# A change to a kernel

A Trainium2 kernel in raw Bass. Each change is traced through the code before it is run; then its result is given, and at the end why.

## The inputs

From the reference program:

~~~python
D_MODEL = 1024
BATCH = 1
SEQ = 256
DEPTH = 2
N_MIXERS = 4
GROUP_WIDTH = D_MODEL // N_MIXERS
HEADS = 4
HEAD_DIM = GROUP_WIDTH // HEADS
CONV_WIDTH = 3
SGU_CHUNK = 128
GLA_KEY_DIM = HEAD_DIM // 2
GLA_GATE_RANK = 16
GLA_GATE_NORMALIZER = 16.0
LA_CHUNK = 16
D_FF = 2816
N_EXPERTS = 8
TOP_K = 2
D_FF_EXPERT = 3584
N_MOD = 6
N_DENSE_LAYERS = (DEPTH + 1) // 2
N_MOE_LAYERS = DEPTH // 2
EPS = 1e-6
PROJ_SIZES = (
    GROUP_WIDTH, GROUP_WIDTH, GROUP_WIDTH,
    GROUP_WIDTH, GROUP_WIDTH,
    HEADS * GLA_KEY_DIM, HEADS * GLA_KEY_DIM, GROUP_WIDTH,
    GLA_GATE_RANK, GROUP_WIDTH,
    GROUP_WIDTH, GROUP_WIDTH, GROUP_WIDTH, GROUP_WIDTH,
)
IN_PROJ_WIDTH = sum(PROJ_SIZES)
N_EVEN = (DEPTH + 1) // 2
N_ODD = DEPTH // 2
RMS_EPS = 1e-6
GDN_HEADS = 4
GDN_DK = 128
GDN_DV = 128
GDN_QK_W = GDN_HEADS * GDN_DK
GDN_V_W = GDN_HEADS * GDN_DV
GDN_CONV = 4
GDN_CHUNK = 64
POOL_WINDOWS = (2, 4, 8, 16)
POOL_GROUPS = len(POOL_WINDOWS)
POOL_GROUP_W = 128
ATT_DH = 128
def setup_inputs(seed=0):
    out = dict(first_inputs(seed))
    for name, value in second_inputs(seed + 1).items():
        if name != "x":
            out[name + "_2"] = value
    return out
def setup_inputs(seed=0):
    import zlib
    import numpy as np
    out = dict(_drawn_inputs(seed))
    spreads = {}
    factors = {'norm_mix_g': 2.978,
     'norm_ffn_g': 3.814,
     'final_norm_g': 2.713,
     'sgu_norm_g': 8.0,
     'sgu_b': 8.0,
     'gla_b_gate': 6.918,
     'gla_norm_g': 8.0,
     'hgrn_lower_bounds': 5.284,
     'hgrn_norm_g': 8.0,
     'ada_b_2': 3.76,
     'norm_mix_2': 8.0,
     'norm_ffn_2': 6.972,
     'gdn_norm_2': 8.0,
     'pool_scale_2': 2.834,
     'att_q_norm_2': 8.0,
     'att_k_norm_2': 21.583,
     'ffn_conv_b_2': 26.535}
    for name, (base, spread) in spreads.items():
        noise = np.random.default_rng([zlib.crc32(name.encode()), seed]).standard_normal(out[name].shape)
        drawn = base * np.exp(spread * noise) if base else spread * noise
        out[name] = jnp.asarray(drawn.astype(out[name].dtype))
    for name, factor in factors.items():
        out[name] = (out[name] * factor).astype(out[name].dtype)
    return out
~~~

## The kernel

This version passes the check below. Parts that the changes do not touch are left out, as marked.

~~~python
from contextlib import ExitStack
import concourse.bass as bass
import numpy as np
from concourse import mybir
F32 = mybir.dt.float32
F32R = mybir.dt.float32r
ALU = mybir.AluOpType
ACT = mybir.ActivationFunctionType
AX = mybir.AxisListType.X
P = 128
D = 1024
KD = D // P
T = 256
NT = T // P
EPS = 1e-6
SLOT = 2048
COLS = 256
RING = 6
MODS = 6 * KD
MOD_SLOTS = MODS * P // COLS
MOD_GROUP = 3
D_FF = 2816
D_FFE = 3584
EXPERTS = 8
DENSE_CHUNKS = D_FF // COLS
# ... lines 26 to 46 left out
        self.sem, self.names, self.count = sem, names.split(), 0
# ... lines 48 to 53 left out
def ffn_slots(first, chunks):
# ... lines 55 to 58 left out
    return up, down, first, first + 3 * chunks - 1
def slot_order(text):
    order = [int(i) if i.isdigit() else i for i in text.split()]
    assert [i for i in order if i != "m"] == list(range(FIRST_PE))
    return order
FIRST_PE = 12 + D // COLS
# ... lines 65 to 72 left out
def stream_plan(plan):
    at, place = 0, {}
    def put(name, n):
        nonlocal at
        place[name] = at
        at += n
    for n, kind in enumerate(plan):
# ... lines 80 to 85 left out
        if not kind.startswith("first"):
            put(f"out{n}", D // COLS)
        put(f"ffn{n}", 3 * (MOE_CHUNKS if kind == "first1" else DENSE_CHUNKS))
    place["end"] = at
    for n in range(len(plan)):
        put(f"mod{n}", (KD, MOD_SLOTS, 0, MOD_SLOTS)[n])
    place["all"] = at
    return place
# ... lines 94 to 126 left out
    at, out = 0, {}
# ... lines 128 to 131 left out
def build_program(nc, x_in, cond_in, params_in, consts_in, stream_in, out, plan=PLAN):
    place = stream_plan(plan)
    total_slots = place["end"]
# ... lines 135 to 137 left out
    with ExitStack() as ctx:
        def sb(name, shape):
            return ctx.enter_context(nc.sbuf_tensor(name, shape, F32))
        def sem(name):
            return ctx.enter_context(nc.semaphore(name))
        def steps(name, names):
            return Steps(sem(name), names)
        work_n = 16888
        shapes = {"ring": [P, RING, SLOT], "yT": [P, KD, T], "proj": [P, 12, 2, T], "ff_hid": [P, 4, T],
                  "work": [P, work_n], "hT": [P, KD, T],
                  "h_heads": [P, NT * 4 * P + 5 * T]}
        rounded = {}
        with ExitStack() as same_place:
            for name, shape in shapes.items():
                rounded[name] = same_place.enter_context(nc.sbuf_tensor(name + "_rounded", shape, F32R))
        ring = sb("ring", shapes["ring"])
        yT = sb("yT", shapes["yT"])
# ... lines 155 to 166 stand in the diff
        flag = ctx.enter_context(nc.sbuf_tensor("flag", [P, 1], mybir.dt.int32))
        mod = sb("mod", [P, 4 * MODS])
        rstd = sb("rstd", [P, T])
        gain = sb("gain", [P, KD])
        lbs = sb("lbs", [P, 2, 2, 2])
        lbw = sb("lbw", [P, 5, 2])
        ff_silu = sb("ff_silu", [P, 4, T])
        ff_mid = sb("ff_mid", [P, 4, T])
# ... lines 175 to 177 left out
        def bank(i, a=0, b=512):
            if i in banks:
                return banks[i][:, a:b]
            two, half = (mid, i - 2) if i < 4 else (pair, i - 6)
            return two[:, 512 * half + a:512 * half + b]
# ... lines 183 to 190 left out
        def take(n):
            taken[0] += n
            assert taken[0] <= work_n, taken[0]
# ... lines 194 to 213 left out
        gku_tok, hku_tok = h_heads[:, NT * 4 * P + 4 * T:], take(2 * T)
        glow = hk[:, 0, 0:T]
        h_scores = h_heads[:, 0:NT * 4 * P].rearrange("p (t n) -> p t n", t=NT)
        h_osq, h_orn = (h_heads[:, NT * 4 * P + a * 2 * T:NT * 4 * P + (a + 1) * 2 * T] for a in range(2))
# ... lines 218 to 221 left out
        g_osq = ff_hid[:, 0:2, :].rearrange("p a t -> p (a t)")
        g_orn = ff_hid[:, 2:4, :].rearrange("p a t -> p (a t)")
# ... lines 224 to 243 left out
        up_high = [[work_r[:, moe_n + (2 * u + half) * SLOT:moe_n + (2 * u + half + 1) * SLOT] for half in range(2)]
                   for u in range(2)]
        down_high = [work_r[:, moe_n + (4 + u) * SLOT:moe_n + (5 + u) * SLOT] for u in range(2)]
        assert moe_n + 6 * SLOT <= work_n
# ... lines 248 to 266 left out
        poolb = [ff_hid[:, :, :], pflat[:, 5120:6144].rearrange("p (n t) -> p n t", n=4)]
# ... lines 268 to 271 left out
        MT = [half.rearrange("p (t n) -> p t n", t=NT)
              for half in (ff_silu[:, :, :].rearrange("p a t -> p (a t)"), h_heads[:, 0:4 * T])]
# ... lines 274 to 280 left out
        qraw, qsq, qrn = (buf[:, :, :].rearrange("p a t -> p (a t)").rearrange("p (a n) -> p a n", a=2)
                          for buf in (ff_silu, ff_mid, ff_hid))
# ... lines 283 to 289 left out
        att_high = [work_r[:, taken[0] + a * SLOT:taken[0] + (a + 1) * SLOT] for a in range(4)]
        att_x_high = rounded["hT"]
        att_x_low = rounded["h_heads"][:, 0:KD * T].rearrange("p (k t) -> p k t", k=KD)
        assert taken[0] + 4 * SLOT <= work_n
        mod_at = work_n - MOD_SLOTS * COLS - MOD_GROUP * SLOT
        mod_ring = work[:, mod_at:mod_at + MOD_GROUP * SLOT].rearrange("p (b n) -> p b n", b=MOD_GROUP)
        later_cond = work[:, work_n - D:work_n]
        lead_ring = work[:, 0:KD * SLOT].rearrange("p (k n) -> p k n", k=KD)
        assert mod_at >= moe_n, (mod_at, moe_n)
# ... lines 299 to 305 stand in the diff
        first_params, params_here = sem("first_params"), sem("params_here")
        ones_here, consts_here, late_consts = sem("ones_here"), sem("consts_here"), sem("late_consts")
        early_params, early_consts = param_at["conv_w"][0], const_at["lower_expert"][0]
        cond_here, cond_act = sem("cond_here"), steps("cond_act", "cond")
        mod_here = [sem(f"mod_here{b}") for b in range(MOD_GROUP)]
        lead_here = [sem(f"lead_here{k}") for k in range(KD)]
# ... lines 312 to 318 left out
        norm_vec = steps("norm_vec", "gain " + " ".join(f"s{k}" for k in range(KD)))
        shift_act = steps("shift_act", " ".join(f"h{k}" for k in range(KD)))
        proj_act = steps("proj_act", "p")
        ffn_half = sem("ffn_half")
        high_act = steps("high_act", "h")
# ... lines 324 to 329 stand in the diff
        ffn_conv = sem("ffn_conv")
        zero_pool = steps("zero_pool", "zero")
        lb_vec = steps("lb_vec", "max d sum inv lb om")
        lb_act = steps("lb_act", "exp")
        glow_pe = steps("glow_pe", "glow z")
# ... lines 335 to 352 left out
        moe_vec = steps("moe_vec", "copy max neg " + " ".join(f"gt{t} eq{t} low{t} sum{t} rk{t}" for t in range(NT)) +
# ... lines 354 to 356 left out
        for r, (here, used) in enumerate(((weights_here, weights_used), (again_here, sem("again_used")))):
            passes.append(dict(
# ... lines 359 to 370 left out
                hid_low=sem(f"moe_hid_low{r}"),
# ... lines 372 to 391 left out
        gdn_pool = steps("gdn_pool", "w2 w4 w8 w16 count less")
# ... lines 393 to 398 left out
        def slot_k(n):
            return ring[:, n % RING, :].rearrange("p (k n) -> p k n", k=KD)
        def down_k(n):
            return ring[:, n % RING, :].rearrange("p (j n) -> p j n", j=2)
        def ff_slot(first, c):
            return first if isinstance(c, int) and c == 0 else first - 1 + 3 * c
        def ff_down(first, c, chunks):
# ... lines 406 to 413 stand in the diff
            visit(1, 1)
            with eng.Fori(1, chunks // 2) as i:
                for u in range(2):
                    visit(2 * i + u, u)
            if chunks % 2:
                visit(chunks - 1, 0)
        def chunks_of(kind):
            return 0 if kind == "first1" else DENSE_CHUNKS
# ... lines 422 to 426 left out
        for kind in plan:
            mid_before.append(total)
            total += 2 * chunks_of(kind) if kind in ("even", "odd") else 0
        conv_before = [2 * DENSE_CHUNKS * sum(k in ("even", "odd") for k in plan[:n]) for n in range(len(plan))]
        proj_before = [sum({"first0": 12, "first1": 12, "even": 10, "odd": 0}[k] for k in plan[:n])
# ... lines 432 to 437 left out
        def slot_at(n, s):
            return place[f"in{n}"] + (PE_AT[plan[n]][s] if plan[n].startswith("first") else s)
        def out_bank(n, s):
            return bank(s)
        def out_released(n, s):
            return (place[f"in{n}"] + 12 if plan[n].startswith("first") else place[f"out{n}"]) + s + 1
# ... lines 444 to 452 left out
        def norm_gain(n, which):
# ... lines 454 to 458 left out
            return param(("norm_mix_2", "norm_ffn_2")[which], {"even": 0, "odd": 1}[kind], 2)
        moe_first = place[f"ffn{plan.index('first1')}"] if "first1" in plan else 0
# ... lines 461 to 478 left out
        def is_first(e, c=0):
            return isinstance(e, int) and e == 0 and c in (0, 1)
        def is_last(e, c=EXPERT_CHUNKS - 1):
            return isinstance(e, int) and e == EXPERTS - 1 and c == EXPERT_CHUNKS - 1
# ... lines 483 to 487 left out
        def _(sp):
            sp.wait_ge(lead_here[5], 16)
            def load(first, end):
# ... lines 491 to 493 left out
                for n in list(range(first, lo)):
                    if n >= RING:
                        sp.wait_ge(weights_used, n - RING + 1)
                    sp.dma_start(ring[:, n % RING, :], stream_in[n]).then_inc(weights_here[n % RING], 16)
                if hi > lo:
                    with sp.Fori(lo // RING, hi // RING) as i:
                        for r in range(RING):
                            sp.wait_ge(weights_used, (i - 1) * RING + r + 1)
                            sp.dma_start(ring[:, r, :],
                                         stream_in[bass.ds(i * RING + r, 1)].rearrange("a p n -> p (a n)"))\
                              .then_inc(weights_here[r], 16)
                for n in range(hi, end):
                    sp.wait_ge(weights_used, n - RING + 1)
                    sp.dma_start(ring[:, n % RING, :], stream_in[n]).then_inc(weights_here[n % RING], 16)
            def load_mixers(n):
                kind, start = plan[n], place[f"in{n}"]
                order, (m, part) = SLOT_ORDER[kind], MOD_IN[kind]
                for i in range(len(order) + RING):
                    at, before = start + i, i - RING
                    if before < 0:
                        if at >= RING:
                            sp.wait_ge(weights_used, at - RING + 1)
                    elif order[before] == "m":
                        sp.wait_ge(mod_part, parts_before(m) + part + MOD_AT[kind].index(before) + 1)
                    else:
                        sp.wait_ge(weights_used, start + order[before] + 1)
                    sp.dma_start(ring[:, at % RING, :], stream_in[at]).then_inc(weights_here[at % RING], 16)
                return start + len(order) + RING
            if "first1" in plan:
                moe_end = moe_first + 3 * MOE_CHUNKS
                load(load_mixers(0), place["in1"])
                load(load_mixers(1), moe_end)
                with sp.If(more_tokens(sp)):
                    sp.wait_ge(weights_used, moe_end)
                    for n in range(RING):
                        sp.dma_start(ring[:, (moe_first + n) % RING, :], stream_in[moe_first + n])\
                          .then_inc(again_here[(moe_first + n) % RING], 16)
                    with sp.Fori(1, 3 * MOE_CHUNKS // RING) as i:
                        for r in range(RING):
                            sp.wait_ge(passes[1]["used"], (i - 1) * RING + r + 1)
                            sp.dma_start(ring[:, (moe_first + r) % RING, :],
# ... lines 535 to 544 left out
        @block.gpsimd
        def _(pool):
            def first_mixers(l):
                n = firsts[l]
                if l == 0:
                    pool.wait_ge(consts_here, 16)
# ... lines 551 to 556 stand in the diff
                pool.memset(gqe, 0.0).then_inc(*zero_pool.step("zero"))
                pool.tensor_tensor(sgu_w, param("sgu_w", LAYER[plan[firsts[l]]], 2).rearrange("p (h t) -> p h t", h=HEADS),
                                   const("upto").unsqueeze(1).to_broadcast([P, HEADS, P]), ALU.mult)\
                    .then_inc(*sgu_pool.step("w"))
                for m, slot, values in (("h", HI, h_values), ("g", AV, g_values)):
# ... lines 562 to 567 left out
            def even_mixers(n):
# ... lines 569 to 586 left out
                for g in range(4):
                    d = poolb[g % 2][:, g, :]
                    last = pool.tensor_tensor(d, d, poolx[:, g, :], ALU.subtract)
                last.then_inc(*gdn_pool.step("less"))
            def feed_forward(n):
                first, before = place[f"ffn{n}"] + 2, dense_before[n] * SPLITS
# ... lines 593 to 606 stand in the diff
                elif kind == "even":
                    even_mixers(n)
                if kind != "first1":
                    feed_forward(n)
        @block.scalar
        def _(act):
            act.dma_start(params[:, 0:early_params], params_in[:, 0:early_params]).then_inc(first_params, 16)
            act.dma_start(consts[:, 0:P], consts_in[:, 0:P]).then_inc(ones_here, 16)
            act.dma_start(cond[:, :], cond_in[0]).then_inc(cond_here, 16)
            for k in range(KD):
                act.dma_start(lead_ring[:, k, :], stream_in[place["mod0"] + k]).then_inc(lead_here[k], 16)
# ... lines 618 to 626 left out
            act.activation(cond[:, :], cond[:, :], ACT.Silu).then_inc(*cond_act.step("cond"))
            def attention_high(n, s):
                at = place[f"in{n}"] + s
                act.wait_ge(weights_here[at % RING], 16 * (at // RING + 1))
                if s >= 4:
                    act.wait_ge(weights_used, at - 3)
                elif s == 0:
                    act.wait_ge(mod_part, parts_before(n + 1))
                act.activation(att_high[s % 4], ring[:, at % RING, :], ACT.Copy).then_inc(*att_high_act.step("w"))
            def norm(n, which):
# ... lines 637 to 643 left out
                first_high = range(3 if plan[n] == "odd" and which == 0 else 0)
# ... lines 645 to 647 left out
                act.activation(rstd[:, :], bank(4, 0, T), ACT.Sqrt, bias=EPS, scale=1.0 / D)\
# ... lines 649 to 654 left out
                for k in range(KD):
                    act.wait_ge(*norm_vec.at(f"s{k}", u))
                    o = att_x_high if plan[n] == "odd" and which == 0 else hT
# ... lines 658 to 661 left out
            def condition(row):
                act.wait_ge(cond_here, 16 * (cond_act.count + 1))
                act.activation(row, row, ACT.Silu).then_inc(*cond_act.step("cond"))
            def load_modulation(m, group, blocks=range(MOD_GROUP)):
                act.wait_ge(mod_part, group * MOD_GROUP + (parts_before(m) - MOD_GROUP + blocks[-1] + 1))
                for b in blocks:
                    act.dma_start(mod_ring[:, b, :],
                                  stream_in[bass.ds(group * MOD_GROUP + (place[f"mod{m}"] + b), 1)]
                                  .rearrange("a p n -> p (a n)")).then_inc(mod_here[b], 16)
            def evacuate(n, slots, places=4):
                for s in slots:
                    act.wait_ge(weights_used, place[f"in{n}"] + s + 1)
                    act.activation(proj[:, s, :, :], bank(s % places).rearrange("p (a t) -> p a t", a=2), ACT.Copy)\
# ... lines 675 to 683 left out
            def first_mixers(l):
                n = firsts[l]
                act.wait_ge(*glow_pe.at("glow", l))
                act.activation(glow[0:16, :], bank(4, 0, T)[0:16, :], ACT.Copy).then_inc(*gla_act.step("glow"))
# ... lines 688 to 710 left out
                act.activation(gku_tok, bank(5, 0, T), ACT.Copy).then_inc(*la_act.step("kug"))
                evacuate(n, [HG], 2)
                act.wait_ge(*la_pe.at("trh", l))
                act.activation(hku_tok, bank(5), ACT.Copy).then_inc(*la_act.step("kuh"))
# ... lines 715 to 741 left out
            def experts(r):
                m, base = passes[r], (moe_first, 0)[r]
# ... lines 744 to 749 left out
                def high(half, s, e, i, u):
                    act.wait_ge(m["here"][(moe_first + s + half) % RING],
                                e * (16 * EXPERT_ROUNDS) + i * 16 + 16 * ((base + s + half) // RING + 1))
                    act.activation(up_high[u][half], ring[:, (moe_first + s + half) % RING, :], ACT.Copy)\
                       .then_inc(m["up_high"], 1)
# ... lines 755 to 764 left out
                def visit(e):
                    def step(i, u, c):
# ... lines 767 to 769 left out
                        if not is_first(e, c):
                            act.wait_ge(m["used"], g * 3 + (base - 1))
                        act.activation(ff_hid_r[:, u, :], bank(4 + u, 0, T), ACT.Copy).then_inc(m["hid_t"], 1)
                        if two_on:
                            high(0, 3 * u + 5, e, i, u)
                        if c == EXPERT_CHUNKS - 1:
                            if not is_first(e):
                                act.wait_ge(m["scattered"], 2 * e)
                            act.wait_ge(m["hid_low"], g + 1)
                            act.activation(put_back, bank(4 + u, T, 2 * T), ACT.Copy).then_inc(m["backs"], 1)
# ... lines 780 to 787 left out
                        if c == EXPERT_CHUNKS - 1:
                            act.wait_ge(m["used"], base + 3 * MOE_CHUNKS if is_last(e) else g * 3 + (base + 5))
# ... lines 790 to 803 left out
            def even_mixers(n):
# ... lines 805 to 830 left out
                for m in range(8):
                    last = act.activation(vb[:, m * P:m * P + P], pair[:, m * P:m * P + P], ACT.Copy,
                                          scale=beta[:, m:m + 1])
                last.then_inc(*gdn_act.step("vb"))
                for l in range(1, LEVELS):
                    for t in range(NT):
                        act.wait_ge(*gdn_pe.at(f"y{l}{t}", 0))
                        act.activation(Y[:, t, :], bank(t), ACT.Copy).then_inc(*gdn_act.step(f"y{l}{t}"))
                act.wait_ge(*gdn_pe.at("pool", 0))
                for g in range(4):
                    last = act.activation(yT[:, 4 + g, :], pair[:, g * T:g * T + T], ACT.Copy,
# ... lines 842 to 844 left out
                act.activation(vnew[:, 0, :], bank(4), ACT.Copy).then_inc(*gdn_act.step("vn0"))
                act.wait_ge(*gdn_pe.at("w", 0))
                act.activation(wTn, bank(5), ACT.Copy, scale=-1.0).then_inc(*gdn_act.step("w"))
                act.wait_ge(*gdn_pe.at("s1", 0))
                act.activation(S1, bank(4), ACT.Copy).then_inc(*gdn_act.step("S1"))
                act.wait_ge(*gdn_pe.at("v1", 0))
                act.activation(vnew[:, 1, :], bank(5), ACT.Copy).then_inc(*gdn_act.step("vn1"))
# ... lines 852 to 858 left out
            def odd_mixers(n):
# ... lines 860 to 866 left out
                def unit_turned(u):
# ... lines 868 to 872 left out
                    last = act.activation(probT[:, u % 2, 0:a, :], bank(4, 0, a * P).rearrange("p (n m) -> p n m", n=a),
                                          ACT.Copy)
                    if blocks > 4:
                        last = act.activation(probT[:, u % 2, 4:6, :],
                                              bank(5, 0, 2 * P).rearrange("p (n m) -> p n m", n=2), ACT.Copy)
                    last.then_inc(*att_act["turned"].step("turned"))
                def unit_out(u):
                    act.wait_ge(*att_pe["out"].at("out", u))
                    act.activation(yT[:, u // 2, u % 2 * P:u % 2 * P + P], bank(3, 0, P), ACT.Copy)\
                       .then_inc(*att_act["out"].step("out"))
                for hp in range(5):
                    for s in range(9):
                        if hp * 9 + s + 3 < 36:
                            attention_high(n, hp * 9 + s + 3)
                        if hp < 4:
                            at, g, j = place[f"in{n}"] + hp * 9 + s, s // 3, s % 3
                            q = hp * 6 + g * 2 + j
                            act.wait_ge(weights_used, at + 1)
                            if j < 2:
                                if q >= 2:
                                    act.wait_ge(*att_vec["qk"].at("qk", q - 2))
                                act.activation(qraw[:, q % 2, :], bank((hp * 9 + s) % 2), ACT.Copy)
                                act.activation(qsq[:, q % 2, :], bank((hp * 9 + s) % 2), ACT.Square)\
                                   .then_inc(*att_act["sq"].step("sq"))
                            else:
                                if hp >= 2 and g == 0:
                                    act.wait_ge(*att_pe["out"].at("out", 4 * (hp - 1) - 1))
                                act.activation(vtok[:, hp % 2, g, :, :],
                                               bank((hp * 9 + s) % 2).rearrange("p (t d) -> p t d", t=2), ACT.Copy)\
# ... lines 902 to 908 left out
                        if hp >= 1 and s >= 2 and s % 2 == 0:
                            unit_out(4 * (hp - 1) + s // 2 - 1)
                        if hp < 4 and s % 3 < 2:
                            act.wait_ge(*att_pe["ms"].at("ms", q))
                            act.activation(qrn[:, q % 2, :], bank(2), ACT.Sqrt, bias=EPS, scale=1.0 / P)\
# ... lines 914 to 921 stand in the diff
                        if c >= 2:
                            act.wait_ge(weights_used, first + 3 * (c - 1) + w)
# ... lines 924 to 930 stand in the diff
                def visit(c, odd):
                    final = isinstance(c, int) and c == DENSE_CHUNKS - 1
                    if plan[n] == "even" and isinstance(c, int) and c < 2:
                        (load_condition if c == 0 else condition)(later_cond)
                    if n == 0 and final:
                        act.wait_ge(mod_part, parts_before(2))
                        load_condition(cond[:, :])
                    if n + 1 < len(plan) and not isinstance(c, int):
                        load_modulation(n + 1, c - 2)
                    if not final:
                        high(c, odd, 0)
                    if isinstance(c, int) and c == 0:
                        high(c, odd, 1)
# ... lines 944 to 949 stand in the diff
                    for j in range(2):
                        t = base + 2 * c + j
                        b = 2 * odd + j
                        if not isinstance(c, int) or c >= 2:
                            act.wait_ge(ffn_hid, t - 3)
                        if kind in ("even", "odd"):
# ... lines 956 to 958 left out
                        if j == 0:
                            act.wait_ge(ffn_half, base // 2 + c + 1)
                        else:
                            act.wait_ge(weights_used, ff_slot(first, c) + 2)
# ... lines 963 to 982 left out
        def _(pe):
            def mm(o, a, b, start=True, stop=True):
                return pe.matmul(o, lhsT=a, rhs=b, start=start, stop=stop, skip_group_check=True)
            def arrive(at, i=None):
                rounds = at // RING + 1
                pe.wait_ge(weights_here[at % RING], 16 * rounds if i is None else i * 16 + 16 * rounds)
            def product(at, to, src, token_major=False, ready=None, used=1):
                arrive(at)
# ... lines 991 to 999 left out
                last.then_inc(weights_used, used)
            def out_part(n, s, t, ks, first, last):
                at = place[f"out{n}"] + s
                if first and t == 0:
                    arrive(at)
# ... lines 1005 to 1034 left out
            def within_chunks(l, m):
                if m == "g":
                    for tt, b in ((0, 4), (1, 6)):
                        mm(bank(b).rearrange("p (h t) -> p h t", h=4), gk[:, 0, tt * P:tt * P + P],
                           gq[:, :, tt * P:tt * P + P]).then_inc(*la_pe.step(("sa", "sb")[tt] + m))
                    return
                for half, b in ((0, 4), (1, 6)):
                    step, r = ("sa", "sb")[half], slice(64 * half, 64 * half + 64)
# ... lines 1043 to 1265 left out
            def odd_mixers(n):
                first = place[f"in{n}"]
                def project_split(s, to, token_major):
                    pe.wait_ge(*att_low_vec.at("w", s))
                    high, low = (w.rearrange("p (k n) -> p k n", k=KD)
# ... lines 1271 to 1279 left out
                    last.then_inc(weights_used, 1)
# ... lines 1281 to 1338 left out
            def late_out(n, s):
                if plan[n] == "even":
# ... lines 1341 to 1344 left out
                    last.then_inc(weights_used, 1)
# ... lines 1346 to 1378 left out
            def experts(r):
                m, base = passes[r], (moe_first, 0)[r]
                def gather(e):
                    pe.wait_ge(m["picks"], e + 1)
                    if isinstance(e, int) and e == 0:
# ... lines 1384 to 1387 left out
                    elif not (isinstance(e, int) and e == 1):
# ... lines 1389 to 1394 left out
                def up(half, s, g, u):
                    pe.wait_ge(m["up_low"], 2 * g + (half + 1))
                    low, high = (w.rearrange("p (k n) -> p k n", k=4)
                                 for w in (ring_r[:, (moe_first + s + half) % RING, :], up_high[u][half]))
                    for k in range(4):
                        d = 4 * half + k
                        mm(bank(2 + u), gathered_high[:, d, :], high[:, k, :], half == 0 and k == 0, False)
                        mm(bank(2 + u), gathered_high[:, d, :], low[:, k, :], False, False)
                        last = mm(bank(2 + u), gathered_low[:, d, :], high[:, k, :], False, half == 1 and k == 3)
# ... lines 1404 to 1416 left out
                def visit(e):
                    def step(i, u, c):
# ... lines 1419 to 1428 left out
                        if not is_first(e, c):
                            pe.wait_ge(m["hid_low"], g - 1)
# ... lines 1431 to 1448 left out
                        pe.wait_ge(m["hid_low"], g + 1)
                        if c == 0 and not is_first(e):
                            pe.wait_ge(m["outs"], e)
                        for b in range(2):
                            for j in range(2):
                                hid_high, hid_low = (ff_hid_r[:, a, j * P:j * P + P] for a in (u, 2 + u))
                                high, low = (w[:, j * D + b * 512:j * D + b * 512 + 512]
                                             for w in (down_high[u], ring_r[:, at, :]))
                                mm(bank(b), hid_high, high, c == 0 and j == 0, False)
                                mm(bank(b), hid_high, low, False, False)
                                last = mm(bank(b), hid_low, high, False, c == EXPERT_CHUNKS - 1 and j == 1)
# ... lines 1460 to 1466 left out
                up(1, 0, 0, 0)
                each_expert(pe, visit)
                scatter(EXPERTS - 1, 0)
                scatter(EXPERTS - 1, 1)
            def feed_forward(n, kind):
# ... lines 1472 to 1480 stand in the diff
                    return mm(o, w[1], x[0], False, stop)
                def up(c, i=None):
                    at = ff_slot(first, c)
                    if c == 1:
                        pe.wait_ge(*low_pool.at("h", dense_before[n]))
                    for w in range(2):
                        if c == 0:
                            arrive(at + w)
                        else:
                            parts = [p.rearrange("p (k n) -> p k n", k=KD) for p in split_here(c, w, i)]
                        for j in range(2):
                            b = 4 + 2 * (c % 2) + j
                            if c >= 2 and w == 0:
                                t = base + 2 * c + j - 3
                                pe.wait_ge(ffn_hid, t if i is None else i * 4 + t)
                            o = bank(b, w * T, w * T + T)
                            for k in range(KD):
# ... lines 1498 to 1501 left out
                                              k == KD - 1)
                                else:
                                    last = mm3(o, [p[:, k, j * P:j * P + P] for p in parts],
                                               (h_high[:, k, :], h_low[:, k, :]), k == 0, k == KD - 1)
                            if w == 1 and j == 0:
# ... lines 1507 to 1523 stand in the diff
                up(0)
                for c in range(2):
                    up(c + 1)
                    down(c)
                with pe.Fori(0, (chunks - 1) // 2 - 1) as i:
# ... lines 1529 to 1531 left out
                for c in range(2 * ((chunks - 1) // 2), chunks - 1):
                    up(c + 1)
                    down(c)
                down(chunks - 1, final=True)
# ... lines 1536 to 1555 left out
        def _(dve):
            def tt(o, a, b, op):
                return dve.tensor_tensor(o, a, b, op)
# ... lines 1559 to 1562 left out
            def dot(slot, row, column):
                for h in range(2):
                    half = slot[:, h * D:h * D + D]
# ... lines 1566 to 1568 left out
            def lead_parts(slots):
                for k in slots:
                    dve.wait_ge(lead_here[k], 16)
                    dot(lead_ring[:, k, :], cond[:, :], lambda h: mod[:, 2 * k + h:2 * k + h + 1])
            def mod_parts(m, group, blocks):
                row = cond[:, :] if plan[m].startswith("first") else later_cond
                if not plan[m].startswith("first"):
                    dve.wait_ge(*cond_act.at("cond", 2))
                for b in blocks:
                    dve.wait_ge(mod_here[b], group * 16 + 16 * (KD * (m // 2) + 1))
                    dot(mod_ring[:, b, :], row,
                        lambda h: mod[:, bass.ds(group * (2 * MOD_GROUP) + (m * MODS + 2 * b + h), 1)])
            def later_part(l, count=1):
                n, (m, part) = firsts[l], MOD_IN[plan[firsts[l]]]
                if l:
                    dve.wait_ge(*cond_act.at("cond", 1))
                for _ in range(count):
                    j = later_done[l]
                    later_done[l] += 1
                    at, a = place[f"in{n}"] + MOD_AT[plan[n]][j], m * MODS + 2 * (part + j)
                    dve.wait_ge(weights_here[at % RING], 16 * (at // RING + 1))
                    dot(ring[:, at % RING, :], cond[:, :], lambda h: mod[:, a + h:a + h + 1])
# ... lines 1591 to 1602 left out
            def attention_low(n, s):
                at = (place[f"in{n}"] + s) % RING
                dve.wait_ge(*att_high_act.at("w", s))
                tt(ring_r[:, at, :], ring[:, at, :], f32(att_high[s % 4]), ALU.subtract)\
                    .then_inc(*att_low_vec.step("w"))
            def attention_input_low(n, k):
                dve.wait_ge(*shift_act.at(f"h{k}", 2 * n))
                stt(att_x_low[:, k, :], yT[:, k, :], mod_columns(n, 0)[:, k:k + 1], f32(att_x_high[:, k, :]),
                    ALU.add, ALU.subtract).then_inc(*att_x_vec.step(f"h{k}"))
# ... lines 1612 to 1639 left out
            def lower_bounds():
# ... lines 1641 to 1644 left out
                tt(lbw[:, 2, :], raw[:, 1, :], lbw[:, 0, :], ALU.subtract).then_inc(*lb_vec.step("d"))
# ... lines 1646 to 1656 left out
            def running(vec, l, run, log, dist, w):
# ... lines 1658 to 1664 left out
                tt(d[1], c[:, :, LA - 1:LA].to_broadcast(shape), c, ALU.subtract).then_inc(*vec.step("dist"))
# ... lines 1666 to 1679 left out
            def states(l, m, state, decay):
                dve.wait_ge(*la_row.at(f"{m}7", l))
                for c in range(1, NCH):
                    tt_, j, odd = (c - 1) // 8, (c - 1) // 2 % 4, (c - 1) % 2
# ... lines 1684 to 1703 left out
            def first_mixers(l):
# ... lines 1705 to 1723 left out
                stt(gz, gz, 0.0, gt, ALU.min, ALU.subtract).then_inc(*gla_vec.step("min"))
# ... lines 1725 to 1800 left out
            def router(n):
# ... lines 1802 to 1810 left out
                for t in range(NT):
# ... lines 1812 to 1816 left out
                    tt(rk_eq, rk_eq, lower, ALU.mult).then_inc(*moe_vec.step(f"low{t}"))
                    dve.wait_ge(*moe_vec.at(f"low{t}", 0))
# ... lines 1819 to 1843 left out
            def experts(r):
# ... lines 1845 to 1853 left out
                def low(half, s, g, u):
                    at = (moe_first + s + half) % RING
                    dve.wait_ge(m["up_high"], 2 * g + (half + 1))
                    tt(ring_r[:, at, :], ring[:, at, :], f32(up_high[u][half]), ALU.subtract).then_inc(m["up_low"], 1)
# ... lines 1858 to 1862 left out
                def hidden_low(g, u):
                    dve.wait_ge(m["hid_t"], g + 1)
                    tt(ff_hid_r[:, 2 + u, :], bank(4 + u, 0, T), f32(ff_hid_r[:, u, :]), ALU.subtract)\
                        .then_inc(m["hid_low"], 1)
                def tokens_low(e):
                    for b in range(2):
                        dve.wait_ge(m["tokens_high"], 2 * e + (b + 1))
                        tt(gathered_low[:, 4 * b:4 * b + 4, :], bank(6 + b).rearrange("p (k m) -> p k m", k=4),
                           f32(gathered_high[:, 4 * b:4 * b + 4, :]), ALU.subtract).then_inc(m["tokens"], 1)
# ... lines 1872 to 1926 left out
            def even_mixers(n):
# ... lines 1928 to 1959 left out
                tt(kdf, pair[:, P - 1:8 * P:P], gccol, ALU.subtract).then_inc(*v.step("dd"))
# ... lines 1961 to 2016 left out
                for t in range(NT):
                    dve.wait_ge(*gdn_pe.at(f"y0{t}", 0))
                    tt(by_head(X[:, t, :]), ident, by_head(bank(t)), ALU.subtract).then_inc(*v.step(f"x0{t}"))
                    dve.wait_ge(*gdn_mask.at(f"m0{t}", 0))
                    tt(by_head(XT[:, t, :]), ident, by_head(MT[0][:, t, :]), ALU.subtract).then_inc(*v.step(f"xt0{t}"))
                after("xt01")
                masks(2)
                for l in range(1, LEVELS):
                    for t in range(NT):
                        if l < LEVELS - 1:
                            dve.wait_ge(*gdn_pe.at(f"zx{l}{t}", 0))
                            after(f"x{l - 1}{t}")
                            tt(X[:, t, :], X[:, t, :], bank(2 + t), ALU.subtract).then_inc(*v.step(f"x{l}{t}"))
                        dve.wait_ge(*gdn_pe.at(f"zt{l}{t}", 0))
                        after(f"xt{l - 1}{t}")
                        tt(XT[:, t, :], XT[:, t, :], bank(4 + t), ALU.subtract).then_inc(*v.step(f"xt{l}{t}"))
# ... lines 2033 to 2087 left out
            def out_update(n):
                g = mod_columns(n, 2)
                dve.wait_ge(*mod_ready(n))
                for s in range(4):
                    if plan[n] == "first1":
                        later_part(1, (4, 2, 2, 0)[s])
                    dve.wait_ge(weights_used, out_released(n, s))
# ... lines 2095 to 2098 left out
            def feed_forward(n, kind):
                base, first, chunks = tiles_before[n], place[f"ffn{n}"], chunks_of(kind)
                convolved = kind in ("even", "odd")
                def visit(c, odd):
                    late = not isinstance(c, int) or c >= 2
                    def up_here(j):
                        if j == 0:
                            dve.wait_ge(ffn_half, base // 2 + c + 1)
                        else:
                            dve.wait_ge(weights_used, ff_slot(first, c) + 2)
                    if convolved:
# ... lines 2110 to 2114 left out
                        for back in range(3):
                            if back:
                                dve.wait_ge(ffn_conv, conv_before[n] + 2 * c + back)
                            for j in range(2):
                                b = 2 * odd + j
                                if back == 0:
                                    up_here(j)
                                    if late:
                                        dve.wait_ge(ffn_silu, base + 2 * c + j - 3)
                                    last = ts(ff_mid[:, b, :], bank(4 + b, 0, T), col(wa, 3, 3 * j + 2),
                                              col(ba, 1, j), ALU.mult, ALU.add)
                                else:
                                    last = stt(ff_mid[:, b, back:T], bank(4 + b, 0, T - back),
                                               col(wa, 3, 3 * j + 2 - back), ff_mid[:, b, back:T], ALU.mult, ALU.add)
                                if back == 2:
# ... lines 2130 to 2143 stand in the diff
                    if d < 6:
                        dve.wait_ge(ffn_out, 3 * sum(k != "first1" for k in plan[:n]) + d // 2 + 1)
                    else:
                        dve.wait_ge(weights_used, first + 3 * chunks)
                    stt(xT[:, d, :], bank(d // 2, d % 2 * T, d % 2 * T + T), g[:, d:d + 1], xT[:, d, :],
# ... lines 2149 to 2151 left out
            dve.wait_ge(*cond_act.at("cond", 0))
# ... lines 2153 to 2181 left out
def column_slots(w, first=0, last=None):
    w = w[:, first:last]
    return w.reshape(KD, P, w.shape[1] // COLS, COLS).transpose(2, 1, 0, 3).reshape(-1, P, SLOT)
def row_slots(w):
    return w.reshape(w.shape[0] // COLS, 2, P, D).transpose(0, 2, 1, 3).reshape(-1, P, SLOT)
def columns(v):
    return np.asarray(v).reshape(-1, P).T
def lay_stream(a, plan):
    place = stream_plan(plan)
    stream = np.empty((place["all"], P, SLOT), np.float32)
    def put(at, slots):
        stream[at:at + len(slots)] = slots
    mods = {"first0": ("w_ada", 0), "first1": ("w_ada", 1), "even": ("ada_w_2", 0), "odd": ("ada_w_2", 1)}
    at_mod = [np.asarray(a[mods[k][0]][mods[k][1]]) for k in plan]
    for n, kind in enumerate(plan):
        rows = row_slots(at_mod[n].T)
        if n != 2:
            put(place[f"mod{n}"], rows[:KD] if n == 0 else rows)
        at = place[f"in{n}"]
        layer = 1 if kind in ("first1", "odd") else 0
# ... lines 2202 to 2210 left out
        elif kind == "even":
# ... lines 2212 to 2214 left out
            put(place[f"out{n}"], column_slots(a["ev_w_out_2"][0]))
        else:
            w = a["od_w_in_2"][0]
            for hp in range(ATT_HEADS // 2):
                for s in range(9):
                    c = s * D + hp * COLS
                    put(at + hp * 9 + s, column_slots(w, c, c + COLS))
            put(place[f"out{n}"], column_slots(a["od_w_out_2"][0]))
        at = place[f"ffn{n}"]
# ... lines 2224 to 2230 left out
        chunks = sum(w1.shape[1] // COLS for w1, _, _ in experts)
        c = 0
        for w1, w3, w2 in experts:
            w1, w3, w2 = column_slots(w1), column_slots(w3), row_slots(w2)
# ... lines 2235 to 2298 left out
~~~

## The check

Each version is built for the chip and then run in the instruction-level simulator with its race detector on. The run must end, and the outputs must be finite and agree with the reference within bounds. A version can fail by a data race, a semaphore race, a deadlock, NaN or inf, wrong values, a read of memory that it has not written, or a refusal by the build. The simulator fills memory that was never written with NaN and refuses most reads of bytes that still belong to an earlier tile.

## Change 1, to the kernel above

~~~diff
--- before.py
+++ after.py
@@ -155,12 +155,12 @@
         proj = sb("proj", shapes["proj"])
         ff_hid = sb("ff_hid", shapes["ff_hid"])
         work = sb("work", shapes["work"])
-        cond = sb("cond", [P, D])
         ring_r, yT_r, ff_hid_r, work_r = (rounded[name] for name in ("ring", "yT", "ff_hid", "work"))
         pflat = proj[:, :, :, :].rearrange("p a b t -> p (a b t)")
         pflat_r = rounded["proj"][:, :, :, :].rearrange("p a b t -> p (a b t)")
         hT = sb("hT", shapes["hT"])
         h_heads = sb("h_heads", shapes["h_heads"])
+        cond = sb("cond", [P, D])
         xT = sb("xT", [P, KD, T])
         consts = sb("consts", [P, const_n])
         params = sb("params", [P, param_n])
@@ -299,7 +299,10 @@
         w_high = [work_r[:, 0:SLOT], work_r[:, SLOT:2 * SLOT], pflat_r[:, 0:SLOT], pflat_r[:, 2 * SLOT:3 * SLOT]]
         h_high = yT_r
         h_low = pflat_r[:, SLOT:2 * SLOT].rearrange("p (k t) -> p k t", k=KD)
-        assert mod_at >= 2 * SLOT
+        ff_down_high = [work_r[:, mod_at + (MOD_GROUP + u) * SLOT:mod_at + (MOD_GROUP + 1 + u) * SLOT] for u in range(2)]
+        assert mod_at >= 2 * SLOT and mod_at + (MOD_GROUP + 2) * SLOT <= work_n - D
+        ff_hid_high, ff_hid_low = (rounded["h_heads"][:, a * 4 * T:(a + 1) * 4 * T].rearrange("p (b t) -> p b t", b=4)
+                                   for a in range(2))
         weights_here = [sem(f"weights_here{i}") for i in range(RING)]
         weights_used = sem("weights_used")
         x_here, stored = sem("x_here"), sem("stored")
@@ -324,6 +327,7 @@
         low_pool = steps("low_pool", "h")
         split_high = sem("split_high")
         split_low = sem("split_low")
+        hid_high, hid_low = sem("hid_high"), sem("hid_low")
         ffn_mid = sem("ffn_mid")
         ffn_silu = sem("ffn_silu")
         ffn_hid = sem("ffn_hid")
@@ -406,8 +410,9 @@
             return first + 3 * chunks - 1 if isinstance(c, int) and c == chunks - 1 else first + 4 + 3 * c
         def f32(ap):
             return ap.bitcast(F32)
-        SPLITS = 2 * (DENSE_CHUNKS - 1)
-        PAIR_SPLITS = 4
+        SPLITS = 3 * (DENSE_CHUNKS - 1) + 1
+        PAIR_SPLITS = 6
+        split_buffers = [w_high[0], w_high[1], ff_down_high[0], w_high[2], w_high[3], ff_down_high[1]]
         dense_before = [sum(k != "first1" for k in plan[:n]) for n in range(len(plan))]
         def each_chunk(eng, chunks, visit):
             visit(0, 0)
@@ -551,6 +556,8 @@
                     pool.wait_ge(params_here, 16)
                 if n:
                     pool.wait_ge(mod_part, parts_before(n + 1))
+                    pool.wait_ge(weights_used, place[f"in{n}"])
+                    pool.wait_ge(split_low, dense_before[n] * SPLITS)
                 else:
                     pool.wait_ge(mod_part, KD)
                 pool.memset(gq, 0.0)
@@ -593,14 +600,15 @@
                 pool.wait_ge(*high_act.at("h", dense_before[n]))
                 pool.tensor_tensor(h_low, hT[:, :, :], f32(h_high[:, :, :]), ALU.subtract)\
                     .then_inc(*low_pool.step("h"))
-                def low(r, q):
-                    at = (first + r // 2 * 3 + r % 2) % RING
+                def low(r, q, high):
+                    at = (first + r) % RING
                     pool.wait_ge(split_high, q + (before + 1))
-                    pool.tensor_tensor(ring_r[:, at, :], ring[:, at, :], f32(w_high[r]), ALU.subtract)\
+                    pool.tensor_tensor(ring_r[:, at, :], ring[:, at, :], f32(high), ALU.subtract)\
                         .then_inc(split_low, 1)
                 with pool.Fori(0, SPLITS // PAIR_SPLITS) as i:
                     for r in range(PAIR_SPLITS):
-                        low(r, i * PAIR_SPLITS + r)
+                        low(r, i * PAIR_SPLITS + r, split_buffers[r])
+                low(0, SPLITS - 1, ff_down_high[0])
             for n, kind in enumerate(plan):
                 if kind.startswith("first"):
                     first_mixers(firsts.index(n))
@@ -914,8 +922,8 @@
                                .then_inc(*att_act["root"].step("root"))
             def feed_forward(n, kind):
                 base, first = tiles_before[n], place[f"ffn{n}"]
-                def high(c, odd, w):
-                    at = 3 * odd + w + 2
+                def high(c, odd, w, final=False):
+                    at = 3 * odd + (0 if final else w) + 2
                     rounds = (first + at) // RING + 1
                     if isinstance(c, int):
                         act.wait_ge(weights_here[(first + at) % RING], 16 * (rounds + (c - odd) // 2))
@@ -924,7 +932,7 @@
                     else:
                         act.wait_ge(weights_here[(first + at) % RING], (c - odd) * 8 + 16 * rounds)
                         act.wait_ge(weights_used, c * 3 + (first + w - 3))
-                    act.activation(w_high[2 * odd + w], ring[:, (first + at) % RING, :], ACT.Copy)\
+                    act.activation(split_buffers[3 * odd + w], ring[:, (first + at) % RING, :], ACT.Copy)\
                        .then_inc(split_high, 1)
                 act.wait_ge(*shift_act.at("h7", 2 * n + 1))
                 act.activation(h_high[:, :, :], hT[:, :, :], ACT.Copy).then_inc(*high_act.step("h"))
@@ -944,6 +952,12 @@
                     tiles(c, odd)
                     if not (isinstance(c, int) and c == 0) and not final:
                         high(c, odd, 1)
+                    act.wait_ge(ffn_hid, base + 2 * c + 2)
+                    if not isinstance(c, int) or c >= 2:
+                        act.wait_ge(weights_used, c * 3 + (first - 1))
+                    act.activation(ff_hid_high[:, 2 * odd:2 * odd + 2, :], ff_hid[:, 2 * odd:2 * odd + 2, :], ACT.Copy)\
+                       .then_inc(hid_high, 1)
+                    high(c, odd, 2, final)
                     if n == 0 and final:
                         condition(cond[:, :])
                 def tiles(c, odd):
@@ -1472,9 +1486,10 @@
                 chunks, first, base = chunks_of(kind), place[f"ffn{n}"], tiles_before[n]
                 splits = dense_before[n] * SPLITS
                 def split_here(c, w, i):
-                    q = splits + 2 * (c - 1) + w + 1
+                    r = 3 * (c - 1) + w
+                    q = splits + r + 1
                     pe.wait_ge(split_low, q if i is None else i * PAIR_SPLITS + q)
-                    return w_high[2 * ((c - 1) % 2) + w], ring_r[:, (first + 3 * c - 1 + w) % RING, :]
+                    return split_buffers[r % PAIR_SPLITS], ring_r[:, (first + 2 + r) % RING, :]
                 def mm3(o, w, x, start, stop):
                     mm(o, w[0], x[0], start, False)
                     mm(o, w[0], x[1], False, False)
@@ -1507,17 +1522,19 @@
                                 last.then_inc(ffn_half, 1)
                         last.then_inc(weights_used, 1)
                 def down(c, i=None, final=False):
-                    at = ff_down(first, c, chunks)
-                    arrive(at, i)
-                    w2 = down_k(at)
-                    t = base + 2 * c + 2
-                    pe.wait_ge(ffn_hid, t if i is None else i * 4 + t)
+                    r = SPLITS - 1 if final else 3 * c + 2
+                    q = splits + r + 1
+                    pe.wait_ge(split_low, q if i is None else i * PAIR_SPLITS + q)
+                    parts = [p.rearrange("p (j n) -> p j n", j=2)
+                             for p in (ff_down_high[c % 2], ring_r[:, (first + 2 + r) % RING, :])]
+                    t = dense_before[n] * DENSE_CHUNKS + c + 1
+                    pe.wait_ge(hid_low, t if i is None else i * 2 + t)
                     for j in range(2):
                         b = 2 * (c % 2) + j
                         for d in range(KD):
-                            last = mm(bank(d // 2, d % 2 * T, d % 2 * T + T), w2[:, j, d * P:d * P + P],
-                                      ff_hid[:, b, :], i is None and c == 0 and j == 0 and d % 2 == 0,
-                                      final and j == 1)
+                            last = mm3(bank(d // 2, d % 2 * T, d % 2 * T + T), [p[:, j, d * P:d * P + P] for p in parts],
+                                       (ff_hid_high[:, b, :], ff_hid_low[:, b, :]),
+                                       i is None and c == 0 and j == 0 and d % 2 == 0, final and j == 1)
                             if final and j == 1 and d in (1, 3, 5):
                                 last.then_inc(ffn_out, 1)
                     last.then_inc(weights_used, 1)
@@ -2130,14 +2147,23 @@
                                     last.then_inc(ffn_mid, 1)
                             if back < 2:
                                 last.then_inc(ffn_conv, 1)
+                    def leave_low():
+                        dve.wait_ge(hid_high, c + (dense_before[n] * DENSE_CHUNKS + 1))
+                        tt(ff_hid_low[:, 2 * odd:2 * odd + 2, :], ff_hid[:, 2 * odd:2 * odd + 2, :],
+                           f32(ff_hid_high[:, 2 * odd:2 * odd + 2, :]), ALU.subtract).then_inc(hid_low, 1)
                     for j in range(2):
                         b = 2 * odd + j
                         dve.wait_ge(ffn_silu, base + 2 * c + j + 1)
                         if late:
                             dve.wait_ge(weights_used, first + 3 * c - 1)
+                            dve.wait_ge(hid_low, c + (dense_before[n] * DENSE_CHUNKS - 1))
                         tt(ff_hid[:, b, :], bank(4 + b, T, 2 * T), ff_silu[:, b, :], ALU.mult).then_inc(ffn_hid, 1)
                     if n + 1 < len(plan) and not isinstance(c, int):
-                        mod_parts(n + 1, c - 2, range(MOD_GROUP))
+                        mod_parts(n + 1, c - 2, range(1))
+                        leave_low()
+                        mod_parts(n + 1, c - 2, range(1, MOD_GROUP))
+                    else:
+                        leave_low()
                 each_chunk(dve, chunks, visit)
                 g = mod_columns(n, 5)
                 for d in range(KD):
~~~

### Trace

1. The hunks, in order.
   - `cond` moves from before `hT` to after `h_heads` in SBUF.
   - `ff_down_high` takes two SLOTs of `work_r`. `ff_hid_high` and `ff_hid_low` take `rounded["h_heads"]`.
   - Semaphores `hid_high` and `hid_low` are new. SPLITS, PAIR_SPLITS and `split_buffers` change.
   - Pool `first_mixers` gains two waits. Pool `low` walks every slot and adds one after the loop.
   - ACT `high` takes `final`. The ACT visit copies `ff_hid` and calls `high(c, odd, 2, final)`.
   - PE `split_here` is renumbered. `down` uses `mm3` and waits on `split_low` and `hid_low`, no longer on `arrive` and `ffn_hid`.
   - DVE gains `leave_low` and a `hid_low` wait, and `mod_parts` is split in two.

2. Do the rounded views land on the right bytes? The rounded tensors are placed in the order ring, yT, proj, ff_hid, work, hT, h_heads and released; the plain ones are then placed. With `cond` between work and hT, the rounded hT began on `cond`. With `cond` after `h_heads`, both orders agree, so `rounded["h_heads"]` is `h_heads`. Its width is 2·4·128 + 5·256 = 2304. The new views take 0:1024 and 1024:2048, which fit. `att_x_high` is now exactly hT and `att_x_low` is h_heads 0:2048. The printed odd norm writes `att_x_high` in place of `hT`. Total space is unchanged.

3. Space inside `work`: `mod_at` = 16888 − 24·256 − 3·2048 = 4600. `ff_down_high` covers 10744:12792 and 12792:14840. `mod_ring` ends at 10744, `later_cond` begins at 15864 and `w_high` ends at 4096. Both parts of the assert hold, and these neighbours do not overlap.

4. Slot numbering with chunks = 11: up(0) uses 0 and 1, up(c) uses 3c−1 and 3c, down(c) uses 3c+4, and down(10) uses 32. With r = slot − 2, up(c) is 3(c−1)+w, down(c) is 3c+2, and the last is 30 = SPLITS − 1, since SPLITS = 31. ACT visit 0 fills slots 2, 3, 4 and visit 1 fills 5, 6, 7, in increasing r. Visit 10 makes one copy with `at = 2`, and 32 % 6 = 2. ACT makes 10·3 + 1 = 31 increments. Pool loops 5·6 = 30 and adds `low(0, 30, ff_down_high[0])` at (first+2)%6. Counts and buffers agree, including r%6 = 2 and 5 for `ff_down_high`.

5. Does `high` with w = 2 overwrite a buffer in use? For c ≥ 2 it waits for `weights_used` ≥ first+3c−1. down(c−2) is slot 3c−2, whose increment gives exactly that count. At c = 10 the integer form gives first+29, the same number. The `weights_here` threshold adds (c−odd)/2 rounds; at c = 10 it adds five, which is slot 32. The load of slot 3c+4 needs `weights_used` first+3c−1, which is met by the same event.

6. Hidden-half handshakes. ACT waits for `ffn_hid` at base+2c+2, then down(c−2), then writes `ff_hid_high`. DVE waits for `hid_high` at c+1 plus 11 per earlier dense layer and writes the low half. That wait also orders the DVE read of its own `ff_hid` write, which the Trainium skill's VectorE page demands, since its DRAIN does not protect a same-engine read-after-write. DVE reuses `ff_hid` after `hid_low` = c−1, which means chunk c−2. That low step had itself waited for the ACT read. PE waits for `hid_low` at c+1; with i it adds 2i, so for c = 2, i = 3 the count is 9, chunk 8. All agree.

7. Can this cycle? At c = 0, ACT issues both highs for up(1) before tiles, so PE up(1) does not depend on the hidden copy. down(0) needs r = 2, which ACT supplies once DVE makes hid 0, and that needs only up(0) and SiLU. At c = 2, DVE waits for down(0), whose copies came in ACT visit 0. At c = 9, `leave_low` waits for ACT visit 9, which waits for DVE products issued before it. `load_modulation` opens each ACT visit and needs the previous group's parts. Those end in DVE visit c−1 after `leave_low`, which needs ACT visit c−1, already past. Splitting the blocks as 0 and then 1, 2 keeps the `mod_part` order. No cycle appears.

8. The accumulation in `down`: `mm3` passes start only to its first product and stop only to its third. For d = 0, start clears the whole bank; by the Trainium skill's PSUM page, d = 1 without start overwrites where the bits are clear, and its second and third products then add. Each bank is started once by its even d at c = 0, j = 0. Moving and stationary operands are all F32R views. `ffn_out` follows the third product of d = 1, 3, 5, when both column halves of the bank are complete.

9. Is raw ring data still read after Pool replaces it? Every slot from 2 on is read as `ring_r` after `split_low`; slots 0 and 1 are not split. Dropping `arrive` in `down` is covered by ACT's `weights_here` wait, then `split_high`, then `split_low`. `weights_used` then frees the slot for SP.

10. Next users of `ff_down_high`. Pool's `sgu_w` write for the second first-type layer could run ahead of PE. The added waits on `weights_used` ≥ place of in{n} and `split_low` ≥ 31 cover PE and Pool's own reads. The count equals first+33, the value that the last DVE update waits for, so it is reachable.

11. The odd layer's `attention_high` for s = 0..2 writes `att_high`. Its printed waits are `weights_here`, reachable from `weights_used` ≥ in3−5, and `mod_part`. Neither covers down(9) or down(10), which read 10744:14840. `taken[0]` is not printed; the assert allows up to 8696, so overlap is possible. The early calls sit inside `norm`, after its left-out first lines, where the input from the preceding update would be awaited; those lines decide whether the last DVE wait `first + 3 * chunks` precedes. Nothing printed shows a failure, but this remains open.

12. Earlier users of `h_heads`: ACT writes there only after `ffn_hid`, which follows the FFN norm and hence the mixers' output. Reuse by `att_x_low` follows the next norm, after all of down(10). The two additional semaphores cannot be summed against the limit from the printed lines.

13. Weighing: counts, buffers, accumulation and waits agree on first, middle and last trips. The riskiest new access is the ACT write into `ff_down_high`, closed by the `weights_used` wait at first+3c−1. The remaining exposure is the early `att_high` write, which would be a data race. The forecast is a pass.

Verdict before the run: it passes the check (chance of passing: 73 in 100).

### Result

The version passed the check. It also gave the right result on a Trainium2 chip.

## Why change 1 passed

A near version failed with a data race:

~~~text
RaceCondition: Single-core race (core 0)
WRITE(h_heads_rounded) without proper synchronization with prior op READ(hT) which is Pool instruction #13, but this WRITE is only synchronized with Pool instructions through #12.
Prior Instruction I-583 :  PL TensorTensor wait:S[high_act]>=1 out=[dt.float32r@proj_rounded_set+2048:[[6144, 128], [1, 2048]]] in=[dt.float32@hT_set:[[2048, 128], [1, 2048]], dt.float32@yT_rounded_set:[[2048, 128], [1, 2048]]] op=AluOpType.subtract  update:S[low_pool]++1
[cut]
~~~

From that version to this one:

~~~diff
--- before.py
+++ after.py
@@ -156,5 +156,4 @@
         ff_hid = sb("ff_hid", shapes["ff_hid"])
         work = sb("work", shapes["work"])
-        cond = sb("cond", [P, D])
         ring_r, yT_r, ff_hid_r, work_r = (rounded[name] for name in ("ring", "yT", "ff_hid", "work"))
         pflat = proj[:, :, :, :].rearrange("p a b t -> p (a b t)")
@@ -162,4 +161,5 @@
         hT = sb("hT", shapes["hT"])
         h_heads = sb("h_heads", shapes["h_heads"])
+        cond = sb("cond", [P, D])
         xT = sb("xT", [P, KD, T])
         consts = sb("consts", [P, const_n])
@@ -557,4 +557,6 @@
                 if n:
                     pool.wait_ge(mod_part, parts_before(n + 1))
+                    pool.wait_ge(weights_used, place[f"in{n}"])
+                    pool.wait_ge(split_low, dense_before[n] * SPLITS)
                 else:
                     pool.wait_ge(mod_part, KD)
~~~

The fragile place is the alias behind `ff_hid_high`. `rounded["h_heads"]` is placed by the order of `shapes`: work, hT, h_heads. The plain tensors must follow the same order. The near version kept `cond` (1024 columns) between `work` and `hT`, so rounded h_heads began 1024 columns into plain hT: `ff_hid_high` (0:1024) lay on hT 1024:2048, and `ff_hid_low` on h_heads 0:1024.

Pool reads all of hT in `pool.tensor_tensor(h_low, hT[:, :, :], ...)`, the prior instruction in the message. The only printed wait on its own increment is PE's `pe.wait_ge(*low_pool.at("h", dense_before[n]))`, under `if c == 1`. ACT's first hidden copy waits for `ffn_hid`, which needs only up(0) and SiLU. The write named in the message as h_heads_rounded, synchronized through Pool #12 and not #13, is therefore likely that ACT copy.

With `cond` declared after `h_heads`, the two layouts agree and the copy touches no byte of hT. The two Pool waits in the same diff stand under `if n`, after the first layer's read that the message names (`S[high_act]>=1`), so they do not order this pair. The deciding rule comes from the code's two allocation orders; the message shows the overlap. The version before the change has the same `cond` offset, but its printed use of rounded h_heads is `att_x_low`, in the odd layer, with no hidden copy there.

The trace in hindsight. Step 2 decided it: "both orders agree". It did not go on to say that the old order would put `ff_hid_high` over hT while Pool's `h_low` read was still possible, and step 13 ranked the `ff_down_high` write as riskiest instead.

Step 7 is false in "`load_modulation` opens each ACT visit": the code calls it only under `not isinstance(c, int)` and `n + 1 < len(plan)`, so not at c = 0, 1 or 10. The absence of a cycle is unaffected.

Steps 6 (the body of PE's loop), 10 (where `sgu_w` lies) and 11 (`taken[0]`) rested on left-out lines. The run settles step 11's early `att_high` write as raising no race in the simulator, and step 12's semaphore total as accepted by the build.

To carry over. When a change begins to write through a second set of names laid over the same SBUF, compare the two allocation orders tensor by tensor and check which other tensor's readers a mismatch would expose.
